# A change to a kernel

A Trainium2 kernel in Tile. Each change is traced through the code before it is run; then its result is given, and at the end why.

## The inputs

From the reference program:

~~~python
D_MODEL = 1024
BATCH = 1
SEQ = 1024
DEPTH = 1
CHUNK = 64
MIX_WIDTH = D_MODEL
ATTN_WIDTH = MIX_WIDTH // 2
LRU_WIDTH = MIX_WIDTH - ATTN_WIDTH
ATTN_HEAD_DIM = 64
ATTN_HEADS = ATTN_WIDTH // (2 * ATTN_HEAD_DIM)
LRU_BLOCKS = 8
LRU_BLOCK_DIM = LRU_WIDTH // LRU_BLOCKS
CONV_WIDTH = 4
LRU_C = 8.0
Q_BLOCK = 128
IN_COLS = 3 * ATTN_WIDTH + 2 * LRU_WIDTH
PEER_HEADS = 8
PEER_N_KEYS = 128
PEER_N_EXPERTS = PEER_N_KEYS * PEER_N_KEYS
PEER_QUERY_DIM = 256
PEER_HALF = PEER_QUERY_DIM // 2
PEER_TOPK = 16
PEER_BLOCK = 128
EPS = 1e-6
kernel_name = "hybrid_diffattn_rglru_peer"
_drawn_inputs = setup_inputs
def setup_inputs(seed: int = 0) -> dict:
    key = jax.random.key(seed)
    ks = jax.random.split(key, 24)
    f32 = jnp.float32
    L, D = DEPTH, D_MODEL
    nrm = lambda k, shape, s: jax.random.normal(k, shape, f32) * s
    a8 = jax.random.uniform(ks[14], (L, LRU_WIDTH), f32, 0.9, 0.999)
    a = a8 ** (1.0 / LRU_C)
    return {
        "x": jax.random.normal(ks[0], (BATCH, SEQ, D), f32),
        "norm1_g": 1.0 + nrm(ks[1], (L, D), 0.02),
        "w_in": nrm(ks[2], (L, D, IN_COLS), D ** -0.5),
        "lambda_q1": nrm(ks[3], (L, ATTN_HEAD_DIM), 0.1),
        "lambda_k1": nrm(ks[4], (L, ATTN_HEAD_DIM), 0.1),
        "lambda_q2": nrm(ks[5], (L, ATTN_HEAD_DIM), 0.1),
        "lambda_k2": nrm(ks[6], (L, ATTN_HEAD_DIM), 0.1),
        "subln_g": 1.0 + nrm(ks[7], (L, 2 * ATTN_HEAD_DIM), 0.02),
        "conv_w": nrm(ks[8], (L, CONV_WIDTH, LRU_WIDTH), CONV_WIDTH ** -0.5),
        "conv_b": nrm(ks[9], (L, LRU_WIDTH), 0.01),
        "w_rec_gate": nrm(ks[10], (L, LRU_BLOCKS, LRU_BLOCK_DIM, LRU_BLOCK_DIM), LRU_BLOCK_DIM ** -0.5),
        "b_rec_gate": nrm(ks[11], (L, LRU_WIDTH), 0.01),
        "w_in_gate": nrm(ks[12], (L, LRU_BLOCKS, LRU_BLOCK_DIM, LRU_BLOCK_DIM), LRU_BLOCK_DIM ** -0.5),
        "b_in_gate": nrm(ks[13], (L, LRU_WIDTH), 0.01),
        "lru_lambda": jnp.log(a) - jnp.log1p(-a),
        "w_out": nrm(ks[15], (L, MIX_WIDTH, D), MIX_WIDTH ** -0.5),
        "norm2_g": 1.0 + nrm(ks[16], (L, D), 0.02),
        "w_query": nrm(ks[17], (L, D, PEER_HEADS * PEER_QUERY_DIM), D ** -0.5),
        "sub_keys_1": nrm(ks[18], (L, PEER_N_KEYS, PEER_HALF), PEER_HALF ** -0.5),
        "sub_keys_2": nrm(ks[19], (L, PEER_N_KEYS, PEER_HALF), PEER_HALF ** -0.5),
        "expert_down": nrm(ks[20], (L, PEER_N_EXPERTS, D), D ** -0.5),
        "expert_up": nrm(ks[21], (L, PEER_N_EXPERTS, D), (PEER_HEADS * PEER_TOPK) ** -0.5),
        "norm_f_g": 1.0 + nrm(ks[22], (D,), 0.02),
    }
def setup_inputs(seed=0):
    import zlib
    import numpy as np
    out = dict(_drawn_inputs(seed))
    spreads = {}
    factors = {'lambda_q1': 4.082,
     'lambda_k1': 3.011,
     'lambda_q2': 55.874,
     'subln_g': 5.137,
     'conv_b': 2.784,
     'b_rec_gate': 64.0,
     'b_in_gate': 64.0,
     'norm2_g': 8.0,
     'norm_f_g': 7.911}
    for name, (base, spread) in spreads.items():
        noise = np.random.default_rng([zlib.crc32(name.encode()), seed]).standard_normal(out[name].shape)
        drawn = base * np.exp(spread * noise) if base else spread * noise
        out[name] = __import__('jax').numpy.asarray(drawn.astype(out[name].dtype))
    for name, factor in factors.items():
        out[name] = (out[name] * factor).astype(out[name].dtype)
    return out
~~~

## The kernel

This version passes the check below. Parts that the changes do not touch are left out, as marked.

~~~python
import math
from contextlib import ExitStack
import concourse.bass as bass
import concourse.tile as tile
from concourse import mybir
from concourse.masks import make_identity
from concourse._compat import with_exitstack
F32 = mybir.dt.float32
F32R = mybir.dt.float32r
BF = mybir.dt.bfloat16
I32 = mybir.dt.int32
U32 = mybir.dt.uint32
AF = mybir.ActivationFunctionType
ALU = mybir.AluOpType
AX = mybir.AxisListType
PSUM = bass.MemoryType.PSUM
DRAM = bass.MemoryType.DRAM
P = 128
S = 1024
D = 1024
KD = D // P
NT = S // P
HEADS = 4
CH = 64
PH = 8
NK = 128
TOPK = 16
NE = NK * NK
EPS = 1e-6
LAMBDA_INIT = 0.8 - 0.6 * math.exp(-0.0)
LRU_C = 8.0
BIG = -3.0e38
NG = 3
ND = NT - NG
TD = ND * P
SLOTS = PH * TOPK
GRP = 32
EG = 8
EQ = 4
EARLY = 4
# ... lines 41 to 50 stand in the diff
ROW_RUNS = [(0, 1), (1, 2), (2, 3), (3, 4), (4, 5), (5, 8), (8, 16)]
def bcast_rows(ap, n):
    return bass.AP(tensor=ap.tensor, offset=ap.offset, ap=[[0, P], [1, n]])
@with_exitstack
def trunk(
    ctx: ExitStack,
    tc: tile.TileContext,
    x, norm1_g, w_qk, w_v, w_lru, lam4, subln_g, conv_w, conv_b, w_ra, b_ra, w_ri, b_ri,
    lru_lam, w_out, norm2_g, w_query, keys_t, down_t, expert_down, expert_up, norm_f_g, out,
):
    nc = tc.nc
    V, A, G, T = nc.vector, nc.scalar, nc.gpsimd, nc.tensor
    const = ctx.enter_context(tc.tile_pool(name="const", bufs=1))
    dram = ctx.enter_context(tc.tile_pool(name="dram", bufs=1, space=DRAM))
    small = ctx.enter_context(tc.tile_pool(name="small", bufs=3))
    ident = const.tile([P, P], F32, name="ident")
    make_identity(nc, ident)
    ident_b = const.tile([P, P], BF, name="ident_b")
    V.tensor_copy(ident_b, ident)
    h_d = dram.tile([NT, P, D], F32, name="h_d")
    def split(src, hi, lo, eng=None):
        A.copy(hi, src)
        (eng or V).tensor_sub(lo, src, hi.bitcast(F32))
    def rstd_of(ss, n, name):
        w = list(ss.shape)
        v = small.tile(w, F32, name=f"{name}_v")
        y = small.tile(w, F32, name=f"{name}_y")
        t = small.tile(w, F32, name=f"{name}_t")
        r = small.tile(w, F32, name=f"{name}_r")
        V.tensor_scalar(v, ss, 1.0 / n, EPS, op0=ALU.mult, op1=ALU.add)
        A.activation(t, v, AF.Sqrt)
        V.reciprocal(y, t)
        V.tensor_mul(t, y, y)
        V.tensor_mul(t, t, v)
        V.tensor_scalar(t, t, -0.5, 1.5, op0=ALU.mult, op1=ALU.add)
        V.tensor_mul(r, y, t)
        return r
    def mm3(ps, wh, wl, mh, ml, first, last, pin=False):
        t = T.matmul(ps, wh, mh, start=first, stop=False)
        if pin:
            tc.keep_in_program_order(t)
        T.matmul(ps, wh, ml, start=False, stop=False)
        T.matmul(ps, wl, mh, start=False, stop=last)
    def interleave(main, other, per):
        due = 0.0
        for _ in main:
            due += per
            while due >= 1.0 - 1e-6:
                due -= 1.0
                next(other, None)
    res = ctx.enter_context(tc.tile_pool(name="res", bufs=1, side="right"))
    eids = [res.tile([P, SLOTS], I32, name=f"eid{i}") for i in range(NG)]
    gates = [res.tile([P, PH, TOPK], F32, name=f"gate{i}") for i in range(NG)]
    mix_stack = ExitStack()
    mix = mix_stack.enter_context(tc.tile_pool(name="mix", bufs=1))
    bmix = mix.tile([P, 4, S], F32, name="bmix")
    amix = {}
    sg = mix.tile([P, 1], F32, name="sg")
    nlam = mix.tile([P, 1], F32, name="nlam")
    mrow = mix.tile([1, P], BF, name="mrow")
    mcol = mix.tile([1, CH], BF, name="mcol")
    qkv_stack = ExitStack()
    qkv = qkv_stack.enter_context(tc.tile_pool(name="qkv", bufs=1))
    qT = qkv.tile([P, HEADS, S], F32, name="qT")
    kT = qkv.tile([P, HEADS, S], F32, name="kT")
    v_sb = qkv.tile([P, NT, HEADS * P], F32, name="v_sb")
    def attend(tb, at, ps_s, ps_t, ps_o):
        K = (tb + 1) * P
        qs = slice(tb * P, (tb + 1) * P)
        o_sb = at.tile([P, HEADS, P], F32, name="o_sb", bufs=1)
        ss = small.tile([P, HEADS], F32, name="ss_o")
        for hd in range(HEADS):
            es = []
            z = small.tile([P, 2], F32, name="z")
            mx = small.tile([P, 2], F32, name="mx")
            for m in range(2):
                ps = ps_s.tile([P, -(-K // 512) * 512], F32, name="ps")
                rows = slice(m * CH, (m + 1) * CH)
                for c0 in range(0, K, 512):
                    c1 = min(K, c0 + 512)
                    last = c1 == K
                    T.matmul(ps[:, c0:c1], qT[rows, hd, qs], kT[rows, hd, c0:c1],
                             start=True, stop=not last)
                    if last:
                        T.matmul(ps[:, K - CH:K], mrow, mcol, start=False, stop=True)
                V.reduce_max(out=mx[:, m:m + 1], in_=ps[:, :K], axis=AX.X)
                V.tensor_scalar(mx[:, m:m + 1], mx[:, m:m + 1], -(CH ** -0.5), None, op0=ALU.mult)
                e = at.tile([P, K], F32, name=f"e{m}", bufs=2 - m)
                A.activation(e, ps[:, :K], AF.Exp, scale=CH ** -0.5, bias=mx[:, m:m + 1],
                             accum_out=z[:, m:m + 1])
                es.append(e)
            rz = small.tile([P, 2], F32, name="rz")
            V.reciprocal(rz, z)
            rho = small.tile([P, 1], F32, name="rho")
            V.scalar_tensor_tensor(rho, z[:, 0:1], rz[:, 1:2], nlam, op0=ALU.mult, op1=ALU.mult)
            V.scalar_tensor_tensor(es[0], es[1], rho, es[0], op0=ALU.mult, op1=ALU.add)
            pT = at.tile([P, tb + 1, P], F32, name="pT")
            for k0 in range(0, tb + 1, 4):
                k1 = min(tb + 1, k0 + 4)
                pt = ps_t.tile([P, 4, P], F32, name="pt")
                for kb in range(k0, k1):
                    T.transpose(pt[:, kb - k0, :], es[0][:, kb * P:(kb + 1) * P], ident)
                A.copy(pT[:, k0:k1, :], pt[:, :k1 - k0, :])
            po = ps_o.tile([P, 512], F32, name="po")
            for kb in range(tb + 1):
                T.matmul(po[:, :P], pT[:, kb, :], v_sb[:, kb, hd * P:(hd + 1) * P],
                         start=kb == 0, stop=kb == tb)
            A.activation(o_sb[:, hd, :], po[:, :P], AF.Copy, scale=rz[:, 0:1])
            junk = at.tile([P, P], F32, name="junk_o", bufs=1)
            A.activation(junk, o_sb[:, hd, :], AF.Square, accum_out=ss[:, hd:hd + 1])
            if hd < HEADS - 1:
                yield
        r = rstd_of(ss, P, "no")
        V.tensor_tensor(o_sb, o_sb, r[:, :, None].broadcast_to([P, HEADS, P]), op=ALU.mult)
        pt = ps_t.tile([P, 4, P], F32, name="pt")
        for hd in range(HEADS):
            T.transpose(pt[:, hd, :], o_sb[:, hd, :], ident)
        amix[tb] = mix.tile([P, HEADS, P], F32, name="amix", tag="am", bufs=NT)
        A.activation(amix[tb], pt, AF.Copy, scale=sg)
        yield
    def attend_all(blocks, *pools):
        for tb in blocks:
            yield from attend(tb, *pools)
    def project_out(blocks, wo, g2b, op, ps_a, ps_t, put):
        def turn(tb, xt):
            for q in range(2):
                pt = ps_t.tile([P, 4, P], F32, name="pt")
                for j in range(4):
                    t = T.transpose(pt[:, j, :], xt[:, (4 * q + j) * P:(4 * q + j + 1) * P], ident)
                    if j == 0:
                        tc.keep_in_program_order(t)
                put(tb, q, pt)
        last = None
        for tb in blocks:
            h = op.tile([P, D], F32, name="h", bufs=1)
            xt = op.tile([P, D], F32, name="xt2", bufs=2)
            qs = slice(tb * P, (tb + 1) * P)
            nc.sync.dma_start(xt, x[qs, :])
            for c in range(2):
                sl = slice(c * 512, c * 512 + 512)
                po = ps_a.tile([P, 512], F32, name="pa")
# ... lines 192 to 196 left out
            ss = small.tile([P, 1], F32, name="ss2")
# ... lines 198 to 204 left out
            last = tb, xt
# ... lines 206 to 214 left out
    with ExitStack() as ph:
# ... lines 216 to 218 left out
        with tc.tile_pool(name="xn", bufs=2) as xn, \
                tc.tile_pool(name="ps_x", bufs=4, space=PSUM) as ps_x:
            g1b = xn.tile([P, D], F32, name="g1b", bufs=1)
            nc.scalar.dma_start(g1b, bcast_rows(norm1_g, D))
            for tb in range(NT):
# ... lines 224 to 226 left out
                ss = small.tile([P, 1], F32, name="ss1")
# ... lines 228 to 231 left out
                for q in range(2):
                    pt = ps_x.tile([P, 4, P], F32, name="pt")
                    for j in range(4):
                        T.transpose(pt[:, j, :], n[:, (4 * q + j) * P:(4 * q + j + 1) * P], ident)
                    sl = (slice(None), slice(4 * q, 4 * q + 4), slice(tb * P, (tb + 1) * P))
# ... lines 237 to 251 left out
        ps_m = ph.enter_context(tc.tile_pool(name="ps_m", bufs=3, space=PSUM))
        def project(wk, w_ap, evac):
            ps = [ps_m.tile([P, 512], F32, name="pp") for _ in range(2)]
            for kh in range(2):
                raw = wk.tile([P, 4, P], F32, name="wraw")
                nc.sync.dma_start(raw, w_ap[:, 4 * kh:4 * kh + 4, :])
                wh = wk.tile([P, 4, P], F32R, name="wh")
                wl = wk.tile([P, 4, P], F32R, name="wl")
                split(raw, wh, wl)
                for half in range(2):
                    sl = slice(half * 512, half * 512 + 512)
                    for k in range(4):
                        mm3(ps[half], wh[:, k, :], wl[:, k, :], nH[:, 4 * kh + k, sl],
                            nL[:, 4 * kh + k, sl], kh == 0 and k == 0, kh == 1 and k == 3)
            for half in range(2):
                evac(slice(half * 512, half * 512 + 512), ps[half])
        wk = ph.enter_context(tc.tile_pool(name="wkl", bufs=3))
        lr = ph.enter_context(tc.tile_pool(name="lr", bufs=1))
        ps_g = ph.enter_context(tc.tile_pool(name="ps_g", bufs=1, space=PSUM))
# ... lines 271 to 290 left out
        A.activation(u, u, AF.Exp, scale=-1.0)
        V.tensor_scalar(acc, u, 2.0, None, op0=ALU.add)
# ... lines 293 to 301 left out
        V.scalar_tensor_tensor(sp, acc, 2.0, sp, op0=ALU.mult, op1=ALU.add)
        for i, f in enumerate((LRU_C, -LRU_C, -2.0 * LRU_C)):
            V.tensor_scalar(spn[:, i, :], sp, f, None, op0=ALU.mult)
        def lru(cts):
            for ct in cts:
                xr = lr.tile([P, 4 + S], F32, name="xr")
                V.memset(xr[:, 0:4], 0.0)
                project(wk, w_lru[ct], lambda sl, ps: A.copy(xr[:, 4 + sl.start:4 + sl.stop], ps))
                yield
                gg = lr.tile([P, S], F32, name="gg")
                project(wk, w_lru[4 + ct],
                        lambda sl, ps: A.activation(gg[:, sl], ps, AF.Gelu_apprx_tanh))
                halves = []
                for c0, pool, tag in ((0, lr, None), (512, mix, "am")):
                    def half(name):
                        if tag:
                            return pool.tile([P, 512], F32, name=name + "h", tag=tag, bufs=NT)
                        return pool.tile([P, 512], F32, name=name)
                    y = lr.tile([P, 512], F32, name="y", bufs=2)
                    A.activation(y, xr[:, 1 + c0:513 + c0], AF.Identity, scale=cw[:, ct, 0:1],
                                 bias=cb[:, ct:ct + 1])
                    for t in range(1, 4):
                        V.scalar_tensor_tensor(y, xr[:, 1 + t + c0:513 + t + c0],
                                               cw[:, ct, t:t + 1], y, op0=ALU.mult, op1=ALU.add)
                    halves.append((c0, y, half("r"), half("ig"), half("a"), half("e2")))
                for c0, y, r, ig, a, e2 in halves:
                    for dst, w, b in ((r, wra, bra), (ig, wri, bri)):
                        ps = ps_g.tile([P, 512], F32, name="pg")
                        T.matmul(ps, w[:, ct, :], y, start=True, stop=True)
                        A.activation(dst, ps, AF.Sigmoid, bias=b[:, ct:ct + 1])
                for c0, y, r, ig, a, e2 in halves:
                    A.activation(a, r, AF.Exp, scale=spn[:, 1, ct:ct + 1])
                    A.activation(e2, r, AF.Exp, scale=spn[:, 2, ct:ct + 1])
                    A.activation(r, r, AF.Tanh, scale=spn[:, 0, ct:ct + 1])
                    V.scalar_tensor_tensor(e2, e2, 1.0, r, op0=ALU.add, op1=ALU.mult)
                    V.tensor_scalar(e2, e2, 1e-12, None, op0=ALU.max)
                before = 0.0
                for c0, y, r, ig, a, e2 in halves:
                    A.activation(e2, e2, AF.Sqrt)
                    V.tensor_mul(ig, ig, y)
                    V.tensor_mul(ig, ig, e2)
                    V.tensor_tensor_scan(y, a, ig, before, op0=ALU.mult, op1=ALU.add)
# ... lines 344 to 352 stand in the diff
            vT = lr.tile([P, S], F32, name="gg")
            project(wk, w_v[hd], lambda sl, ps: A.copy(vT[:, sl], ps))
            for t0 in range(0, NT, 4):
                pt = ps_m.tile([P, 4, P], F32, name="pp")
# ... lines 357 to 367 stand in the diff
        kt = qp.tile([P, 2, NK], F32, name="kt", bufs=1)
        nc.scalar.dma_start(kt, keys_t.rearrange("s d k -> d s k"))
        for ct in range(2 * PH):
            ps = [ps_m.tile([P, 512], F32, name="pa") for _ in cuts]
            for kh in range(2):
                raw = qp.tile([P, 4, P], F32, name="wraw")
                nc.sync.dma_start(raw, w_query[ct, :, 4 * kh:4 * kh + 4, :])
                wh = qp.tile([P, 4, P], F32R, name="wh")
                wl = qp.tile([P, 4, P], F32R, name="wl")
                split(raw, wh, wl)
                for p, (c0, c1) in zip(ps, cuts):
                    for k in range(4):
                        kk = 4 * kh + k
                        mm3(p[:, :c1 - c0], wh[:, k, :], wl[:, k, :], xH[:, kk, c0:c1],
                            xL[:, kk, c0:c1], kk == 0, kk == KD - 1)
            qt = qp.tile([P, n], F32, name="qt")
            for p, (c0, c1) in zip(ps, cuts):
                A.copy(qt[:, c0:c1], p[:, :c1 - c0])
            s = qp.tile([P, nb, NK], F32, name="s")
            for t0 in range(0, nb, 4):
                t1 = min(nb, t0 + 4)
                pss = ps_s.tile([P, 4, NK], F32, name="pa")
                for t in range(t0, t1):
                    T.matmul(pss[:, t - t0, :], qt[:, t * P:(t + 1) * P], kt[:, ct % 2, :],
                             start=True, stop=True)
                A.copy(s[:, t0:t1, :], pss[:, :t1 - t0, :])
            for t in range(nb):
                largest16(v12[:, t, ct, :], i12[:, t, ct, :], s[:, t, :])
            yield
# ... lines 397 to 402 left out
    th_i = const.tile([P, TOPK, TOPK], BF, name="th_i")
    th_n = const.tile([P, TOPK, TOPK], BF, name="th_n")
    th_j = const.tile([P, TOPK, TOPK], BF, name="th_j")
    for m in range(TOPK):
        V.memset(th_i[:, m, :], float(ROW_S[m]))
        V.memset(th_n[:, m, :], float(ROW_N[m - 1] if m else 0))
        V.memset(th_j[:, m, :], float(m))
    def over_heads(t):
        return t[:, None, :, :].broadcast_to([P, PH, TOPK, TOPK])
# ... lines 412 to 416 left out
    def top_k(v12, i12, tk, k1, k2, gate):
        v1, v2 = v12[:, 0::2, :], v12[:, 1::2, :]
        cand = tk.tile([P, PH, NCAND], F32, name="cand")
        for r0, r1 in ROW_RUNS:
# ... lines 421 to 423 left out
            V.tensor_tensor(o, v1[:, :, r0:r1, None].broadcast_to([P, PH, w, n]),
                            v2[:, :, None, 0:n].broadcast_to([P, PH, w, n]), op=ALU.add)
        sc16 = tk.tile([P, PH, TOPK], F32, name="sc16")
        pos = tk.tile([P, PH, TOPK], U32, name="pos")
        for hh in range(PH):
            largest16(sc16[:, hh, :], pos[:, hh, :], cand[:, hh, :])
        ex = tk.tile([P, PH, TOPK], F32, name="ex")
        z = small.tile([P, PH], F32, name="zk")
        V.tensor_tensor(ex, sc16, sc16[:, :, 0:1].broadcast_to([P, PH, TOPK]), op=ALU.subtract)
        A.activation(ex, ex, AF.Exp)
        V.tensor_reduce(out=z, in_=ex, axis=AX.X, op=ALU.add)
# ... lines 435 to 446 stand in the diff
        def passed(t, th):
# ... lines 448 to 455 stand in the diff
        V.tensor_tensor(wt, ge, over_heads(th_n), op=ALU.mult)
        tree_sum(jb, wt)
        V.tensor_sub(jb, pb, jb)
        passed(jb, th_j)
        key_at(k2, 1)
    def final_norm(acc, tmp, tb):
        ss = small.tile([P, 1], F32, name="ss3")
        A.activation(tmp, acc, AF.Square, accum_out=ss)
        r = rstd_of(ss, D, "n3")
        V.scalar_tensor_tensor(tmp, acc, r, gfb, op0=ALU.mult, op1=ALU.mult)
        nc.sync.dma_start(out[tb * P:(tb + 1) * P, :], tmp)
    x2_d = dram.tile([NG, P, D], F32, name="x2_d")
    head_stack = ExitStack()
    v12_stack = ExitStack()
    vp = v12_stack.enter_context(tc.tile_pool(name="v12_g", bufs=1, side="right"))
    v12 = vp.tile([P, NG, 2 * PH, TOPK], F32, name="v12")
    i12 = vp.tile([P, NG, 2 * PH, TOPK], U32, name="i12")
    wo_pool = head_stack.enter_context(tc.tile_pool(name="wo", bufs=1))
    wo, g2b = load_out(wo_pool)
    at = head_stack.enter_context(tc.tile_pool(name="at_d", bufs=2))
    ps_s = head_stack.enter_context(tc.tile_pool(name="ps_sd", bufs=2, space=PSUM))
    ps_t = head_stack.enter_context(tc.tile_pool(name="ps_td", bufs=1, space=PSUM))
# ... lines 478 to 483 stand in the diff
        def put(tb, q, pt):
            sl = (slice(None), slice(4 * q, 4 * q + 4), slice(tb * P, (tb + 1) * P))
            split(pt, xH[sl], xL[sl])
        with tc.tile_pool(name="op_g", bufs=1) as op:
            interleave(project_out(range(NG), wo, g2b, op, ps_a, ps_t, put), rest,
                       A_OUT / (NG + 1))
        with tc.tile_pool(name="qp_g", bufs=3, side="right") as qp:
            interleave(query(xH, xL, NG, v12, i12, qp, ps_a, ps_a), rest, A_QRY / (2 * PH))
    with tc.tile_pool(name="tk_g", bufs=1, side="right") as tk:
        for tb in range(NG):
            k1 = tk.tile([P, PH, TOPK], BF, name="k1")
            k2 = tk.tile([P, PH, TOPK], BF, name="k2")
            top_k(v12[:, tb], i12[:, tb], tk, k1, k2, gates[tb])
            V.scalar_tensor_tensor(eids[tb], k1.rearrange("p h r -> p (h r)"), float(NK),
                                   k2.rearrange("p h r -> p (h r)"), op0=ALU.mult, op1=ALU.add)
    v12_stack.close()
    gx = ctx.enter_context(tc.tile_pool(name="gx", bufs=1, side="right"))
    rows = ctx.enter_context(tc.tile_pool(name="rows", bufs=5, side="right"))
    def gathered():
        def gather(table, tb, s):
            r = rows.tile([P, D], F32, name="row")
            nc.gpsimd.indirect_dma_start(
                out=r, out_offset=None, in_=table,
                in_offset=bass.IndirectOffsetOnAxis(ap=eids[tb][:, s:s + 1], axis=0))
            return r
        for tb in range(NG):
# ... lines 510 to 516 left out
            def down(g):
                for s in range(g * GRP, (g + 1) * GRP):
                    r = gather(expert_down, tb, s)
                    tc.keep_in_program_order(V.scalar_tensor_tensor(
                        r, r, 1.0, x2, op0=ALU.mult, op1=ALU.mult, accum_out=act[:, s:s + 1]))
                    yield
                sl = slice(g * GRP, (g + 1) * GRP)
                A.activation(w[:, sl], act[:, sl], AF.Gelu_apprx_tanh)
                V.tensor_mul(w[:, sl], w[:, sl], gate[:, sl])
            def up(g):
                for s in range(g * GRP, (g + 1) * GRP):
                    r = gather(expert_up, tb, s)
                    tc.keep_in_program_order(V.scalar_tensor_tensor(
                        acc, r, w[:, s:s + 1], acc, op0=ALU.mult, op1=ALU.add))
# ... lines 531 to 538 left out
    steps = gathered()
    due = [0.0]
    def gather_steps(n):
        due[0] += n
        while due[0] >= 1.0 - 1e-6:
            due[0] -= 1.0
            next(steps, None)
    with tc.tile_pool(name="x2T", bufs=1, side="right") as x2T_pool:
        x2T = x2T_pool.tile([P, KD, TD], F32, name="x2T")
# ... lines 548 to 554 stand in the diff
                    next(rest, None)
                gather_steps(G_OUT / (ND + 1))
        head_stack.close()
        qkv_stack.close()
        mix_stack.close()
        xd = ctx.enter_context(tc.tile_pool(name="xd", bufs=1))
        xH = xd.tile([P, KD, TD], F32R, name="xdH")
        xL = xd.tile([P, KD, TD], F32R, name="xdL")
        for k in range(KD):
            split(x2T[:, k, :], xH[:, k, :], xL[:, k, :])
    gf_pool = ctx.enter_context(tc.tile_pool(name="gf", bufs=1, side="right"))
    gfb = gf_pool.tile([P, D], F32, name="gfb")
    nc.scalar.dma_start(gfb, bcast_rows(norm_f_g, D))
    HT = TD // 2
    act_d = {}
    gw_d = dram.tile([TD // TG, P, NK, TG], F32, name="gw_d")
    def down_all(e, dp, ga, ps_d, pin=False):
        pd = [ps_d.tile([P, 512], F32, name="pd") for _ in range(2)]
        for kh in range(2):
            raw = dp.tile([P, 4, P], F32, name="draw", bufs=3)
            nc.sync.dma_start(raw, down_t[e, :, 4 * kh:4 * kh + 4, :])
            wh = dp.tile([P, 4, P], F32R, name="dh")
            wl = dp.tile([P, 4, P], F32R, name="dl")
            split(raw, wh, wl)
            for c in range(2):
                sl = slice(c * HT, (c + 1) * HT)
                for k in range(4):
                    mm3(pd[c][:, :HT], wh[:, k, :], wl[:, k, :], xH[:, 4 * kh + k, sl],
                        xL[:, 4 * kh + k, sl], kh == 0 and k == 0, kh == 1 and k == 3,
                        pin and kh == 0 and c == 0 and k == 0)
        for c in range(2):
            A.activation(ga[:, c * HT:(c + 1) * HT], pd[c][:, :HT], AF.Gelu_apprx_tanh)
    early = [e for g in range(NK // EG) for e in range(g * EG, g * EG + EARLY)]
    with ExitStack() as ph:
        dp = ph.enter_context(tc.tile_pool(name="dp0", bufs=2))
        ps_d = ph.enter_context(tc.tile_pool(name="ps_d0", bufs=3, space=PSUM))
        todo = iter(early)
        left = [0.0]
        def early_downs(n):
            left[0] += n
            while left[0] >= 1.0 - 1e-6:
                left[0] -= 1.0
                e = next(todo, None)
                if e is None:
                    return
                ga = dp.tile([P, TD], F32, name="ga0", bufs=3)
                down_all(e, dp, ga, ps_d, pin=True)
                act_d[e] = dram.tile([P, TD], F32, name=f"act{e}")
                nc.scalar.dma_start(act_d[e], ga)
        vp = v12_stack.enter_context(tc.tile_pool(name="v12_d", bufs=1, side="right"))
        v12 = vp.tile([P, ND, 2 * PH, TOPK], F32, name="v12")
        i12 = vp.tile([P, ND, 2 * PH, TOPK], U32, name="i12")
# ... lines 607 to 625 stand in the diff
                gate = gate.rearrange("p h r -> p (h r)")
                for i in range(2, 5):
# ... lines 628 to 639 stand in the diff
        ps_g = ph.enter_context(tc.tile_pool(name="ps_g0", bufs=3, space=PSUM))
        key_f = oh.tile([P, P], F32, name="key_f", bufs=1)
        G.iota(key_f, pattern=[[1, P]], base=0, channel_multiplier=0,
# ... lines 643 to 678 stand in the diff
    for b in range(ND):
        nc.scalar.dma_start(acc[b], h_d[NG + b])
    with ExitStack() as ph:
        dp = ph.enter_context(tc.tile_pool(name="dp1", bufs=2))
        wp = ph.enter_context(tc.tile_pool(name="wp", bufs=EG + 1))
        gp = ph.enter_context(tc.tile_pool(name="gp", bufs=2))
        ps_d = ph.enter_context(tc.tile_pool(name="ps_d1", bufs=3, space=PSUM))
        ps_u = ph.enter_context(tc.tile_pool(name="ps_u", bufs=5, space=PSUM))
        gws = {}
        ws = {}
        def weigh(e):
            if e % EQ == 0:
                gws[e // EQ] = gw = gp.tile([P, TD // TG, EQ * TG], F32, name="gw")
                nc.sync.dma_start(gw, gw_d[:, :, e:e + EQ, :].rearrange("a p e t -> p a (e t)"))
            gw = gws[e // EQ]
            ga = dp.tile([P, TD], F32, name="ga")
# ... lines 695 to 698 left out
            j = e % EQ
            gv = ga.rearrange("p (a t) -> p a t", t=TG)
            V.tensor_tensor(gv, gv, gw[:, :, j * TG:(j + 1) * TG], op=ALU.mult)
            wh = wp.tile([P, TD], F32R, name="w_h")
            wl = wp.tile([P, TD], F32R, name="w_l")
            split(ga, wh, wl)
            ws[e] = (wh, wl)
        for e in range(EG):
# ... lines 707 to 715 stand in the diff
                    nc.sync.dma_start(raw, expert_up[e * P:(e + 1) * P, sl])
                    uh = dp.tile([P, 512], F32R, name="uh")
                    ul = dp.tile([P, 512], F32R, name="ul")
                    split(raw, uh, ul)
# ... lines 720 to 730 stand in the diff
        o = rows.tile([P, D], F32, name="row")
        final_norm(acc[b], o, NG + b)
def kernel(**inputs):
    import numpy as _np
    import concourse.bacc as _bacc
    import concourse.tile as _tile
    from concourse import mybir as _mybir
    from concourse.bass_utils import run_bass_kernel_spmd as _run
# ... lines 739 to 741 left out
    def cols(v):
        return v.reshape(-1, P).T
    w_in = a["w_in"][0]
    host = {
        "x": a["x"][0],
        "norm1_g": a["norm1_g"][0],
        "w_qk": tiles(w_in[:, 0:1024], P),
# ... lines 749 to 751 left out
        "subln_g": a["subln_g"].T,
# ... lines 753 to 762 left out
        "keys_t": _np.stack([a["sub_keys_1"][0].T, a["sub_keys_2"][0].T]),
        "down_t": a["expert_down"][0].reshape(NK, P, KD, P).transpose(0, 3, 2, 1),
# ... lines 765 to 770 left out
    for name, v in host.items():
        v = _np.ascontiguousarray(v)
        arrays[f"in_{name}"] = v
        args.append(nc.dram_tensor(f"in_{name}", v.shape, _mybir.dt.from_np(v.dtype),
                                   kind="ExternalInput").ap())
    args.append(nc.dram_tensor("out_0", (S, D), _mybir.dt.float32, kind="ExternalOutput").ap())
# ... lines 777 to 780 left out
~~~

## The check

Each version is built for the chip and then run in the instruction-level simulator with its race detector on. The run must end, and the outputs must be finite and agree with the reference within bounds. A version can fail by a data race, a semaphore race, a deadlock, NaN or inf, wrong values, a read of memory that it has not written, or a refusal by the build. The simulator fills memory that was never written with NaN and refuses most reads of bytes that still belong to an earlier tile. Tile gives a tile its slot at its first write; tiles of one tag take their slots in the order in which the code first writes them, while other ready work may be reordered; a deadlock over slots is found when the kernel is built.

## Change 1, to the kernel above

~~~diff
--- before.py
+++ after.py
@@ -41,10 +41,11 @@
 TG = 32
 ACT_PARTS = 1
 TB = 16
-A_OUT, A_QRY = 2, 14
+A_ATT, A_OUT, A_QRY = 4, 2, 10
 G_OUT, G_QRY, G_TOPK, G_OH = 40, 60, 0, 140
 G_UP = 2 * NG * SLOTS - (G_OUT + G_QRY + G_TOPK + G_OH)
-E_QRY, E_TOPK, E_OH = 4, 20, 34
+E_QRY, E_TOPK, E_OH = 8, 20, 26
+LAST = 12
 ROW_N = [TOPK // (i + 1) for i in range(TOPK)]
 ROW_S = [sum(ROW_N[:i]) for i in range(TOPK)]
 NCAND = sum(ROW_N)
@@ -344,9 +345,9 @@
                     before = y[:, 511:512]
                     V.tensor_mul(bmix[:, ct, c0:c0 + 512], y, gg[:, c0:c0 + 512])
                 yield
-        for _ in lru((0, 1)):
-            pass
         for hd in range(HEADS):
+            for _ in lru((hd,)):
+                pass
             project(wk, w_qk[4 + hd], lambda sl, ps: A.copy(kT[:, hd, sl], ps))
             project(wk, w_qk[hd], lambda sl, ps: A.copy(qT[:, hd, sl], ps))
         for hd in range(HEADS):
@@ -357,11 +358,6 @@
                 for t in range(4):
                     T.transpose(pt[:, t, :], vT[:, (t0 + t) * P:(t0 + t + 1) * P], ident)
                 A.copy(v_sb[:, t0:t0 + 4, hd * P:(hd + 1) * P], pt)
-        at = ph.enter_context(tc.tile_pool(name="at_g", bufs=2))
-        ps_s = ph.enter_context(tc.tile_pool(name="ps_sg", bufs=2, space=PSUM))
-        ps_t = ph.enter_context(tc.tile_pool(name="ps_tg", bufs=1, space=PSUM))
-        ps_o = ph.enter_context(tc.tile_pool(name="ps_og", bufs=1, space=PSUM))
-        interleave(lru((2, 3)), attend_all(range(NG), at, ps_s, ps_t, ps_o), HEADS * NG / 4)
     def query(xH, xL, nb, v12, i12, qp, ps_m, ps_s):
         n = nb * P
         cuts = [(0, n)] if n <= 512 else [(0, n // 2), (n // 2, n)]
@@ -435,12 +431,12 @@
         V.reciprocal(z, z)
         V.tensor_tensor(gate, ex, z[:, :, None].broadcast_to([P, PH, TOPK]), op=ALU.mult)
         ib = tk.tile([P, 2 * PH, TOPK], BF, name="ib")
-        V.tensor_copy(ib, i12)
+        A.copy(ib, i12)
         db = tk.tile([P, 2 * PH, TOPK], BF, name="db")
         V.tensor_copy(db[:, :, 0:1], ib[:, :, 0:1])
         V.tensor_sub(db[:, :, 1:16], ib[:, :, 1:16], ib[:, :, 0:15])
         pb = tk.tile([P, PH, TOPK], BF, name="pb")
-        V.tensor_copy(pb, pos)
+        A.copy(pb, pos)
         ge = tk.tile([P, PH, TOPK, TOPK], BF, name="ge")
         wt = tk.tile([P, PH, TOPK, TOPK], BF, name="wt")
         jb = tk.tile([P, PH, TOPK], BF, name="jb")
@@ -448,8 +444,9 @@
             V.tensor_tensor(ge, t[:, :, None, :].broadcast_to([P, PH, TOPK, TOPK]), over_heads(th),
                             op=ALU.is_ge)
         def key_at(dst, half):
-            V.tensor_tensor(wt, ge, db[:, half::2, :, None].broadcast_to([P, PH, TOPK, TOPK]),
-                            op=ALU.mult)
+            dx = tk.tile([P, PH, TOPK, TOPK], BF, name="dx")
+            A.copy(dx, db[:, half::2, :, None].broadcast_to([P, PH, TOPK, TOPK]))
+            V.tensor_tensor(wt, ge, dx, op=ALU.mult)
             tree_sum(dst, wt)
         passed(pb, th_i)
         key_at(k1, 0)
@@ -478,6 +475,7 @@
     ps_o = head_stack.enter_context(tc.tile_pool(name="ps_od", bufs=1, space=PSUM))
     ps_a = head_stack.enter_context(tc.tile_pool(name="ps_a", bufs=2, space=PSUM))
     rest = attend_all(range(NG, NT), at, ps_s, ps_t, ps_o)
+    interleave(attend_all(range(NG), at, ps_s, ps_t, ps_o), rest, A_ATT / (HEADS * NG))
     with tc.tile_pool(name="xg", bufs=1, side="right") as xg:
         xH = xg.tile([P, KD, NG * P], F32R, name="xgH")
         xL = xg.tile([P, KD, NG * P], F32R, name="xgL")
@@ -548,7 +546,7 @@
         def put(tb, q, pt):
             A.copy(x2T[:, 4 * q:4 * q + 4, (tb - NG) * P:(tb - NG + 1) * P], pt)
         with tc.tile_pool(name="op_d", bufs=1) as op:
-            n_rest = HEADS * ND - A_OUT - A_QRY
+            n_rest = HEADS * ND - A_ATT - A_OUT - A_QRY
             ready = n_rest // HEADS
             for _ in project_out(range(NG, NT), wo, g2b, op, ps_a, ps_t, put):
                 for _ in range(-(-n_rest // (ND - ready))):
@@ -607,19 +605,25 @@
         with tc.tile_pool(name="qp_d", bufs=3) as qp, \
                 tc.tile_pool(name="ps_q", bufs=3, space=PSUM) as ps_m, \
                 tc.tile_pool(name="ps_qs", bufs=2, space=PSUM) as ps_s:
-            for n, _ in enumerate(query(xH, xL, ND, v12, i12, qp, ps_m, ps_s)):
+            for _ in query(xH, xL, ND, v12, i12, qp, ps_m, ps_s):
                 gather_steps(G_QRY / (2 * PH))
-                if n >= 2 * PH - E_QRY:
-                    early_downs(1)
+                early_downs(E_QRY / (2 * PH))
         sl_pool = ph.enter_context(tc.tile_pool(name="sl", bufs=1))
         slot_t = [sl_pool.tile([P, 5, P], BF, name=f"slot_t{b}") for b in range(ND)]
         slot_a = [sl_pool.tile([P, ACT_PARTS, P], F32, name=f"slot_a{b}") for b in range(ND)]
         with ExitStack() as p2:
             tk = p2.enter_context(tc.tile_pool(name="tk_d", bufs=1, side="right"))
             ps_t = p2.enter_context(tc.tile_pool(name="ps_k", bufs=2, space=PSUM))
+            def turn(b, five):
+                pt = ps_t.tile([P, 5, P], BF, name="ptk")
+                for i in range(5):
+                    T.transpose(pt[:, i, :], five[:, i, :], ident_b)
+                A.copy(slot_t[b], pt)
+                A.copy(slot_a[b], pt[:, 5 - ACT_PARTS:5, :])
+            last = None
             for b in range(ND):
                 early_downs(E_TOPK / ND)
-                five = tk.tile([P, 5, P], BF, name="five")
+                five = tk.tile([P, 5, P], BF, name="five", bufs=2)
                 gate = tk.tile([P, PH, TOPK], F32, name="gate_d")
                 top_k(v12[:, b], i12[:, b], tk, five[:, 1, :].rearrange("p (h r) -> p h r", h=PH),
                       five[:, 0, :].rearrange("p (h r) -> p h r", h=PH), gate)
@@ -628,12 +632,11 @@
                     V.tensor_copy(five[:, i, :], gate)
                     if i < 4:
                         V.tensor_sub(gate, gate, five[:, i, :])
-                pt = ps_t.tile([P, 5, P], BF, name="ptk")
-                for i in range(5):
-                    T.transpose(pt[:, i, :], five[:, i, :], ident_b)
-                A.copy(slot_t[b], pt)
-                A.copy(slot_a[b], pt[:, 5 - ACT_PARTS:5, :])
+                if last:
+                    turn(*last)
+                last = b, five
                 gather_steps(G_TOPK / ND)
+            turn(*last)
         v12_stack.close()
         oh = ph.enter_context(tc.tile_pool(name="oh", bufs=2))
         st_pool = ph.enter_context(tc.tile_pool(name="stage", bufs=2))
@@ -643,36 +646,49 @@
                allow_small_or_imprecise_dtypes=True)
         key_t = oh.tile([P, P, TB], BF, name="key_t", bufs=1)
         V.tensor_copy(key_t, key_f[:, :, None].broadcast_to([P, P, TB]))
-        for tg in range(TD // TG):
-            st = st_pool.tile([P, NK, TG], F32, name="st")
-            for t0 in range(0, TG, TB):
-                b, tt = divmod(tg * TG + t0, P)
-                def per_slot(i):
-                    return slot_t[b][:, i, None, tt:tt + TB].broadcast_to([P, P, TB])
-                o2 = oh.tile([P, P, TB], BF, name="o2")
-                o1 = oh.tile([P, P, TB], BF, name="o1", bufs=1)
-                V.tensor_tensor(o2, key_t, per_slot(0), op=ALU.is_equal)
-                V.tensor_tensor(o1, key_t, per_slot(1), op=ALU.is_equal)
-                parts = []
-                for i in range(2, 5):
-                    op = oh.tile([P, P, TB], BF, name=f"o1_{i}")
-                    if i < 5 - ACT_PARTS:
-                        V.tensor_tensor(op, o1, per_slot(i), op=ALU.mult)
-                    else:
-                        for t in range(TB):
-                            A.activation(op[:, :, t], o1[:, :, t], AF.Copy,
-                                         scale=slot_a[b][:, i - 5 + ACT_PARTS, tt + t:tt + t + 1])
-                    parts.append(op)
-                for t4 in range(0, TB, 4):
-                    ps = ps_g.tile([P, 4, P], F32, name="pg")
-                    for t in range(t4, t4 + 4):
-                        for i, op in enumerate(parts):
-                            T.matmul(ps[:, t - t4, :], o2[:, :, t], op[:, :, t],
-                                     start=i == 0, stop=i == 2)
-                    A.copy(st[:, :, t0 + t4:t0 + t4 + 4], ps.rearrange("p t i -> p i t"))
-                early_downs(E_OH * TB / TD)
-                gather_steps(G_OH * TB / TD)
-            nc.scalar.dma_start(gw_d[tg], st)
+        def one_hots(t0):
+            b, tt = divmod(t0, P)
+            def per_slot(i):
+                return slot_t[b][:, i, None, tt:tt + TB].broadcast_to([P, P, TB])
+            o2 = oh.tile([P, P, TB], BF, name="o2")
+            o1 = oh.tile([P, P, TB], BF, name="o1", bufs=1)
+            V.tensor_tensor(o2, key_t, per_slot(0), op=ALU.is_equal)
+            V.tensor_tensor(o1, key_t, per_slot(1), op=ALU.is_equal)
+            parts = []
+            for i in range(2, 5):
+                op = oh.tile([P, P, TB], BF, name=f"o1_{i}")
+                if i < 5 - ACT_PARTS:
+                    V.tensor_tensor(op, o1, per_slot(i), op=ALU.mult)
+                else:
+                    for t in range(TB):
+                        A.activation(op[:, :, t], o1[:, :, t], AF.Copy,
+                                     scale=slot_a[b][:, i - 5 + ACT_PARTS, tt + t:tt + t + 1])
+                parts.append(op)
+            return o2, parts
+        def weights(t0, o2, parts):
+            if t0 % TG == 0:
+                sts[t0 // TG] = st_pool.tile([P, NK, TG], F32, name="st")
+            st = sts[t0 // TG]
+            for t4 in range(0, TB, 4):
+                ps = ps_g.tile([P, 4, P], F32, name="pg")
+                for t in range(t4, t4 + 4):
+                    for i, op in enumerate(parts):
+                        T.matmul(ps[:, t - t4, :], o2[:, :, t], op[:, :, t],
+                                 start=i == 0, stop=i == 2)
+                c = t0 % TG + t4
+                A.copy(st[:, :, c:c + 4], ps.rearrange("p t i -> p i t"))
+            if (t0 + TB) % TG == 0:
+                nc.scalar.dma_start(gw_d[t0 // TG], st)
+        sts = {}
+        last = None
+        for t0 in range(0, TD, TB):
+            now = one_hots(t0)
+            early_downs(E_OH * TB / TD)
+            if last:
+                weights(*last)
+            last = t0, *now
+            gather_steps(G_OH * TB / TD)
+        weights(*last)
         early_downs(len(early))
     acc_pool = ctx.enter_context(tc.tile_pool(name="acc", bufs=1))
     acc = [acc_pool.tile([P, D], F32, name=f"acc{b}") for b in range(ND)]
@@ -707,9 +723,12 @@
             weigh(e)
         n_steps = 2 * NK
         for g in range(NK // EG):
-            for half in range(2):
+            for second in range(2):
+                half = (g + second) % 2
                 sl = slice(half * 512, half * 512 + 512)
-                pu = [ps_u.tile([P, 512], F32, name="pu") for _ in range(ND)]
+                begin, end = second or g == 0, not second or g + 1 == NK // EG
+                if begin:
+                    pu = [ps_u.tile([P, 512], F32, name="pu") for _ in range(ND)]
                 for j in range(EG):
                     e = g * EG + j
                     raw = dp.tile([P, 512], F32, name="uraw", bufs=3)
@@ -720,11 +739,12 @@
                     wh, wl = ws[e]
                     for b in range(ND):
                         bs = slice(b * P, (b + 1) * P)
-                        mm3(pu[b], wh[:, bs], wl[:, bs], uh, ul, j == 0, j == EG - 1)
-                    if half == 1 and g + 1 < NK // EG:
+                        mm3(pu[b], wh[:, bs], wl[:, bs], uh, ul, begin and j == 0,
+                            end and j == EG - 1)
+                    if second and g + 1 < NK // EG:
                         weigh(e + EG)
-                    gather_steps(G_UP / n_steps)
-                for b in range(ND):
+                    gather_steps(G_UP / (n_steps - LAST))
+                for b in range(ND if end else 0):
                     V.tensor_add(acc[b][:, sl], acc[b][:, sl], pu[b])
         gather_steps(2 * NG * SLOTS + 1)
     for b in range(ND):
~~~

### Trace

1. The diff in order.
   - Constants: `A_ATT, A_OUT, A_QRY = 4, 2, 10`; `E_QRY, E_TOPK, E_OH = 8, 20, 26`; `LAST = 12`. These are pacing counts.
   - `lru((hd,))` now runs inside the k/q projection loop. It touches `lr`, tag "am" of `mix`, and `bmix`.
   - Pools `at_g`, `ps_sg`, `ps_tg`, `ps_og` and their interleave of lru(2,3) with attention blocks 0 to 2 are removed.
   - `A.copy(ib, i12)` and `A.copy(pb, pos)` move from Vector to Scalar.
   - `key_at` gets a new tile `dx` in `tk`.
   - `interleave(attend_all(range(NG), at, ...), rest, ...)` is added on the `at_d`, `ps_sd`, `ps_td`, `ps_od` pools.
   - `n_rest` subtracts `A_ATT`; early_downs in the query loop is respread.
   - `five` gets `bufs=2`, and `turn` runs one block late.
   - `one_hots` and `weights` are split and skewed by one trip; `sts` holds the stage tiles.
   - In the up phase, `half = (g + second) % 2` lets `pu` accumulate across two groups.
   - The gather pace divides by `n_steps - LAST`.

2. Pacing. Attention of blocks 3 to 7 has HEADS*ND = 20 yields. The new interleave takes 4, project_out 2, query 10. So `n_rest` = 20-4-2-10 = 4 and `ready` = 1, the same numbers as 20-2-14 before. Early downs: 16 groups times 4 give 64; 8+20+26 = 54 are paced and the final `early_downs(len(early))` takes the other 10. Gather steps that run ahead end in `next(steps, None)`, which is harmless. The counts agree.

3. lru order. For hd = 0..3 `lru((hd,))` writes `bmix[:, ct]` for ct = hd, so all four are written before any later use. Tag "am" has `bufs=NT` = 8: each ct takes 4 (r, ig, a, e2), 16 in all, each last read within its own ct. The eight `amix` tiles come after and stay live. Can an lru tile need a slot that an amix holds? No: all 16 precede the first amix write in code order. `gg` has one buffer; vT takes the slot after the last `bmix` product. This closes.

4. The new interleave and its buffers. Both generators receive the same `at, ps_s, ps_t, ps_o`. Inside `attend`: `o_sb = at.tile([P, HEADS, P], F32, name="o_sb", bufs=1)`, written a head at a time by `A.activation(o_sb[:, hd, :], po[:, :P], AF.Copy, scale=rz[:, 0:1])`, with `yield` after heads 0, 1 and 2, and another after the block's amix write. So an `o_sb` stays live across three yields. `po` comes from `ps_od`, bufs=1. Do the two generators interleave while an `o_sb` is live?

5. The first trips by hand. per = A_ATT/(HEADS*NG) = 4/12 = 1/3, and main yields 12 times.
   - Main step 1: block 0, head 0. `po(0,0)` is filled, then emptied into `o_sb(0)[:,0]`. `o_sb(0)` holds the only slot. due = 0.33.
   - Main step 2: head 1. due = 0.67.
   - Main step 3: head 2. due = 1.0, which meets `due >= 1.0 - 1e-6`, so `next(other)` runs.
   - Rest step 1: block 3, head 0. `po(3,0)` takes the only po slot after `po(0,2)` is read. Its evacuation is the first write of `o_sb(3)`.
   - Main step 4: block 0, head 3. `po(0,3)` is written, then evacuated into `o_sb(0)[:,3]`; the normalisation and four transposes follow and end the use of `o_sb(0)`.

6. Could the scheduler untangle this by running main step 4 before rest's evacuation? `o_sb(3)` needs the release of `o_sb(0)`, which depends on all its accessors: the head-3 write, the `junk` Square, the multiply by r, the transposes. The head-3 write needs `po(0,3)`. Tag `po` has one slot, and its tiles are first written in code order: `po(3,0)` before `po(0,3)`. `po(3,0)` is released only when its Copy into `o_sb(3)` has been done. The ring is therefore: Copy of `po(3,0)` waits for the slot of `o_sb(0)`; `o_sb(0)` waits for the Copy of `po(0,3)`; `po(0,3)` waits for the slot of `po(3,0)`; that waits for the Copy of `po(3,0)`.

7. Is there any way out? `o_sb` carries an explicit `bufs=1`, so the `bufs=2` of `at_d` does not apply. `ps_od` has `bufs=1` and the `po` tile sets none of its own. Reordering other ready work moves neither first write. In the former code blocks 0 to 2 used `at_g` and `ps_og`, closed with that phase, and `rest` was then the only user of `at_d`, interleaved with project_out and query, which hold no `o_sb`. The removed phase, with its pools, was what kept the two streams apart.

8. Remaining places. `A.copy` from uint32 to bf16: key indices stay below 128 and positions below `NCAND`, exact in bf16. `dx` is [8,16,16] bf16, 4 KiB per partition in `tk`, written whole before its read; the totals with the pools open beside `tk` cannot be formed from the printed lines. `five` with two buffers: `turn(b)` is emitted in trip b+1, before trip b+2 reuses the slot, and the last `turn` sits inside the `with` on p2.

9. One-hots: trip 1 makes `o2(1)` and its parts, then `weights(0)`; trip 2 then takes slot 0 again. Two buffers suffice. `st` is created at t0 % 32 == 0 and stored after t0 % 32 == 16, its 32 columns covered by c = 0..12 and 16..28.

10. Up phase: g=0 does half 0 with begin and end, then half 1 with begin only; g=1 finishes half 1 without a new start, then begins half 0; g=15 ends its second half. Each half sees every group once. The five `pu` tiles fill five banks, and start is set once per accumulation; the Trainium skill's PSUM page says that a matmul without the first flag adds where the bit is set, so carrying the sum over is sound. `weigh(e + EG)` allocates after `ws[e]` is last used, within EG+1 buffers.

11. Weighing. Everything outside the new interleave closes as far as the printed lines allow. The ring in step 6 rests on two single-slot tags whose write order is fixed by the code, so it holds on every schedule, already at rest's first step. Slots are assigned while the kernel is built, so the forecast is a deadlock found there, over `o_sb` and `po`.

Verdict before the run: it deadlocks (chance of passing: 3 in 100).

### Result

The version deadlocked.

~~~text
DeadlockException: Deadlock detected!
Tile xt2_2827 (needed by I-2828, InstDMACopy from kernel.py::189) is waiting for a slot of tag 'xt2' (without tag= or offset=, a tile's tag is its name) of pool 'op_g' (bufs=2); all of that tag's slots are held by xt2_2691, xt2_2730.
Tile o_sb_2162 (needed by I-2197, InstActivation from kernel.py::159) is waiting for a slot of tag 'o_sb' (without tag= or offset=, a tile's tag is its name) of pool 'at_d' (bufs=1); all of that tag's slots are held by o_sb_2070.
Tile po_2225 (needed by I-2226, InstMatmult from kernel.py::157) is waiting for a slot of tag 'po' (without tag= or offset=, a tile's tag is its name) of pool 'ps_od' (bufs=1); all of that tag's slots are held by po_2192.
Tile rz_2299 (needed by I-2300, InstReciprocal from kernel.py::144) is waiting for a slot of tag 'rz' (without tag= or offset=, a tile's tag is its name) of pool 'small' (bufs=3); all of that tag's slots are held by rz_2180, rz_2216, rz_2267.
Tile e0_2322 (needed by I-2323, InstActivation from kernel.py::140) is waiting for a slot of tag 'e0' (without tag= or offset=, a tile's tag is its name) of pool 'at_d' (bufs=2); all of that tag's slots are held by e0_2258, e0_2290.
Tile ps_2353 (needed by I-2354, InstMatmult from kernel.py::133) is waiting for a slot of tag 'ps' (without tag= or offset=, a tile's tag is its name) of pool 'ps_sd' (bufs=2); all of that tag's slots are held by ps_2317, ps_2324.
Tile e1_2329 (needed by I-2330, InstActivation from kernel.py::140) is waiting for a slot of tag 'e1' (without tag= or offset=, a tile's tag is its name) of pool 'at_d' (bufs=1); all of that tag's slots are held by e1_2297.
If the tiles on a line above must be live at the same time, raise bufs= for their tag or give some of them another tag.
  line 797, in kernel: with _tile.TileContext(nc, schedule_with_timeline_sim=True) as tc:
~~~

## Trying a fix

Step 6 found this ring: `o_sb_2162`, the rest stream's, waits at I-2197 for `o_sb_2070`; that tile's head 3 needs `po_2225`, which waits at I-2226 for `po_2192`, emptied only by I-2197. The two streams need separate `o_sb` slots while interleaved.

~~~diff
--- before.py
+++ after.py
@@ -116,8 +116,8 @@
     kT = qkv.tile([P, HEADS, S], F32, name="kT")
     v_sb = qkv.tile([P, NT, HEADS * P], F32, name="v_sb")
-    def attend(tb, at, ps_s, ps_t, ps_o):
+    def attend(tb, at, o_pool, ps_s, ps_t, ps_o):
         K = (tb + 1) * P
         qs = slice(tb * P, (tb + 1) * P)
-        o_sb = at.tile([P, HEADS, P], F32, name="o_sb", bufs=1)
+        o_sb = o_pool.tile([P, HEADS, P], F32, name="o_sb", bufs=1)
         ss = small.tile([P, HEADS], F32, name="ss_o")
         for hd in range(HEADS):
@@ -475,6 +475,8 @@
     ps_o = head_stack.enter_context(tc.tile_pool(name="ps_od", bufs=1, space=PSUM))
     ps_a = head_stack.enter_context(tc.tile_pool(name="ps_a", bufs=2, space=PSUM))
-    rest = attend_all(range(NG, NT), at, ps_s, ps_t, ps_o)
-    interleave(attend_all(range(NG), at, ps_s, ps_t, ps_o), rest, A_ATT / (HEADS * NG))
+    rest = attend_all(range(NG, NT), at, at, ps_s, ps_t, ps_o)
+    with tc.tile_pool(name="o_g", bufs=1) as o_g:
+        interleave(attend_all(range(NG), at, o_g, ps_s, ps_t, ps_o), rest,
+                   A_ATT / (HEADS * NG))
     with tc.tile_pool(name="xg", bufs=1, side="right") as xg:
         xH = xg.tile([P, KD, NG * P], F32R, name="xgH")
~~~

Each stream now owns one `o_sb` slot, so `po_2192` can be emptied and `po_2225` can follow. `ss_o` has three slots for two live tiles; the other shared tags are done within a step. `o_g` adds 2 KiB only before `xg`, `op_g` and `qp_g` open, so later totals keep their size. A fault hidden behind the first is the remaining risk, and a modest one. Chance of passing: 85 in 100.

The patched version passed the check.

The run confirms that separate `o_sb` slots cure the fault for the check, and `dx` fits; the patched version was not run on a chip. The interleave stays whole, at 2 KiB per partition while `o_g` is open. A later pool placed on those bytes waits for their last use. One correction: "the other shared tags are done within a step" is false of "am", whose `amix` tiles outlive the interleave in `NT` = 8 slots.

## Why change 1 failed

The deciding rule comes from the check's text: tiles of one tag are first written in the order in which the code writes them, so the two `po` writes cannot change places. Before the change, blocks 0 to 2 drew from `at_g` and `ps_og`, and `rest` alone drew from `at_d` and `ps_od`, so neither stream could hold an `o_sb` or `po` slot that the other needed. The `xt2`, `rz`, `e0`, `e1` and `ps` lines are likely work queued behind the ring.

On a chip. The build stops while the instructions are being ordered, so no program exists and nothing reaches a chip.

The trace in hindsight. The forecast was right, and steps 5 and 6 decided it. Step 8 left the totals with the pools open beside `tk` open, since not all their lines are printed; the patched version keeps `dx` and the second buffer of `five`, and it built and passed, so they fit. It also keeps the skewed `weights` and the alternating `pu` halves, so its pass agrees with steps 8 to 10, though no run tested any of these hunks alone.

To carry over. When two generators that share tags are interleaved, check whether a tile stays live across a yield and whether its tag has slots for all the tiles that are then live. Where it has not, follow the code order of first writes on each shared tag at each switch to see whether one stream's release waits on the other's.
